# A change to a kernel

A Trainium2 kernel in raw Bass. Each change is traced through the code before it is run; then its result is given, and at the end why.

## The inputs

From the reference program:

~~~python
D_MODEL = 1024
BATCH = 1
SEQ = 512
DEPTH = 2
DEC_BATCH = 8
DEC_SEQ = 16
PAST_LEN = 256
CHUNK = 64
Q_BLOCK = 128
EPS = 1e-6
FOX_HEADS = 6
FOX_DIM = 64
FOX_W = FOX_HEADS * FOX_DIM
DSA_HEADS = 4
DSA_DIM = 64
DSA_W = DSA_HEADS * DSA_DIM
IDX_HEADS = 8
IDX_DIM = 32
TOPK_MAX = 256
MLA_HEADS = 6
MLA_Q_LORA = 256
MLA_KV_LORA = 128
MLA_NOPE = 64
MLA_ROPE = 32
MLA_V = 64
MLA_W = MLA_HEADS * MLA_V
ROPE_THETA = 10000.0
REL_BUCKETS = 32
REL_MAX_DIST = 128
D_FF = -(-8 * D_MODEL // (3 * 256)) * 256
IN_SPLITS = (FOX_W, FOX_W, FOX_W, FOX_HEADS,
             DSA_W, DSA_DIM, DSA_DIM, IDX_HEADS * IDX_DIM, IDX_DIM, IDX_HEADS,
             MLA_Q_LORA, MLA_KV_LORA, MLA_ROPE)
D_IN = sum(IN_SPLITS)
kernel_name = 'hybrid_streaming_encoder_step'
~~~

The reference program's inputs, by name, type and shape:

~~~text
x_prompt: float32 [1, 512, 1024]
x_sample: float32 [8, 16, 1024]
cache_fox_k: float32 [2, 8, 256, 6, 64]
cache_fox_v: float32 [2, 8, 256, 6, 64]
cache_fox_logf: float32 [2, 8, 256, 6]
cache_dsa_k: float32 [2, 8, 256, 64]
cache_dsa_v: float32 [2, 8, 256, 64]
cache_idx_k: float32 [2, 8, 256, 32]
cache_mla_ckv: float32 [2, 8, 256, 128]
cache_mla_kpe: float32 [2, 8, 256, 32]
rel_bias: float32 [32, 4]
norm_mix: float32 [2, 1024]
w_in: float32 [2, 1024, 2254]
fox_gq: float32 [2, 64]
fox_gk: float32 [2, 64]
fox_bf: float32 [2, 6]
dsa_gq: float32 [2, 64]
dsa_gk: float32 [2, 64]
idx_gk: float32 [2, 32]
mla_gqa: float32 [2, 256]
mla_wqb: float32 [2, 256, 576]
mla_gqn: float32 [2, 64]
mla_gqr: float32 [2, 32]
mla_gkv: float32 [2, 128]
mla_gkr: float32 [2, 32]
mla_wkvb: float32 [2, 128, 768]
mla_gkn: float32 [2, 64]
w_fox_out: float32 [2, 384, 1024]
w_dsa_out: float32 [2, 256, 1024]
w_mla_out: float32 [2, 384, 1024]
w_gate: float32 [2, 1024, 3072]
w_o: float32 [2, 1024, 1024]
norm_ffn: float32 [2, 1024]
w_ffn_in: float32 [2, 1024, 5632]
w_ffn_out: float32 [2, 2816, 1024]
~~~

## The kernel

This version passes the check below. Parts that the changes do not touch are left out, as marked.

~~~python
from contextlib import ExitStack
import concourse.bass as bass
from concourse import mybir
F32 = mybir.dt.float32
F32R = mybir.dt.float32r
BF16 = mybir.dt.bfloat16
ALU = mybir.AluOpType
ACT = mybir.ActivationFunctionType
AX = mybir.AxisListType
P = 128
D, DEPTH, SEQ, DECB, DECT, PAST = 1024, 2, 512, 8, 16, 256
FH, DH, MH, IH = 6, 4, 6, 8
HD, IDM, ROPE = 64, 32, 32
QL, KVL = 256, 128
DFF = 2816
TT = (SEQ + DECB * DECT) // P
PT_TILES = SEQ // P
NTOK = TT * P
HALF = NTOK // 2
KD = D // P
MD = HD + ROPE
EPS = 1e-6
K_PROMPT = min(256, SEQ // 4)
K_SAMPLE = min(256, (PAST + DECT) // 4)
PAD = -K_SAMPLE % 8
NEG, FILL, PICKED, PICK_AT, HUGE = -1e30, -3.0e38, -3.3e38, -3.2e38, 3.0e38
IDX_SCALE = float(IDM) ** -0.5 * float(IH) ** -0.5
GROUPS = [(1158, 384), (1542, 296), (0, 384), (384, 384), (768, 390), (1838, 416)]
FF_GROUPS = [8, 8, 6]
C_IN = 0
C_GATE = C_IN + 4 * len(GROUPS)
C_O = C_GATE + 4 * KD
C_FF = C_O + 8
CHUNKS = C_FF + sum(3 * k for k in FF_GROUPS)
# ... lines 35 to 40 left out
NCONST = _at
# ... lines 42 to 46 left out
NMASK = _at
# ... lines 48 to 53 left out
NGAIN = _at
# ... lines 55 to 64 left out
SIDE = [[] for _ in range(N_ITEMS + 4)]
# ... lines 66 to 99 left out
ROOT, ROOT_WIDTHS = {}, []
# ... lines 101 to 106 left out
RSLOT = 4
class Signal:
    def __init__(self, sem, per_layer=0, credit=0):
        self.sem, self.per_layer, self.credit = sem, per_layer, credit
    def at(self, layer, n):
        return layer * self.per_layer + (self.credit + n)
def build_program(nc, io):
    ctx = ExitStack()
    with ctx:
        def sig(name, per_layer=0, credit=0):
            return Signal(ctx.enter_context(nc.semaphore(name)), per_layer, credit)
# ... lines 118 to 122 left out
        def place(name, shape, off, dt=F32):
            return nc.alloc_sbuf_tensor_at(name, shape, dt, offset=off)
        r0 = take(2 * KD * NTOK * 4)
        r1 = take(2 * KD * NTOK * 4)
# ... lines 127 to 140 left out
        r_s = take(12800)
# ... lines 142 to 150 left out
        h_hi = place("h_hi", [P, KD, NTOK], r0, F32R)
        h_lo = place("h_lo", [P, KD, NTOK], r0 + KD * NTOK * 4, F32R)
# ... lines 153 to 180 left out
        x_sb = place("x_sb", [P, TT, D], r_x)
        raw = [place(f"raw{k}", [P, 1024], r_w + 4096 * k) for k in range(2)]
        w_hi = [place(f"w_hi{k}", [P, 1024], r_w + 8192 + 4096 * k, F32R) for k in range(2)]
        w_lo = [place(f"w_lo{k}", [P, 1024], r_w + 16384 + 4096 * k, F32R) for k in range(2)]
        consts = place("consts", [P, NCONST], r_c)
        masks = place("masks", [P, NMASK], r_masks, BF16)
        masks_f32 = place("masks_f32", [P, NMASK], r1)
        gains = place("gains", [P, NGAIN], r_g)
        gcol = place("gcol", [P, 5], r_gc)
        xn = place("xn", [P, 2, D], r_s)
# ... lines 191 to 223 left out
        wqb = place("wqb", [P, 2, 576], r_wqb)
# ... lines 225 to 270 left out
        ktbd = place("ktbd", [P, 2, PAST], r_qa + 2048)
# ... lines 272 to 279 stand in the diff
        mhalf = place("mhalf", [P, 18], r_sm + 64)
        lnss = place("lnss", [P, 8], r_sm + 160)
        lnr = place("lnr", [P, 8], r_sm + 192)
        eps = place("eps", [P, 1], r_sm + 224)
# ... lines 284 to 292 left out
        ps = ctx.enter_context(nc.psum_tensor("ps", [P, 8, 512], F32))
        ident = cst("ident")
        STORED = 16 * TT
        chunk_landed = [sig(f"chunk_landed{k}", 16 * CHUNKS // 2) for k in range(2)]
        hi_made, lo_made, w_used = sig("hi_made", CHUNKS), sig("lo_made", CHUNKS, 2), sig("w_used", CHUNKS, 2)
        const_in, tab_in, tab_done, tab_out, tab_saved = (
# ... lines 299 to 305 stand in the diff
        row_groups = len(GROUPS) + 2 + 2 * len(FF_GROUPS)
        tile_done, proj_out = sig("tile_done", row_groups * (TT - 1)), sig("proj_out", len(GROUPS) * TT)
        x_added = sig("x_added", (2 + 2 * len(FF_GROUPS)) * TT, TT)
        y_done, mix_ready = sig("y_done", 2 * KD), sig("mix_ready", KD)
        gate_ready, y_used = sig("gate_ready", 3 * KD, 3), sig("y_used", 3 * KD, 3)
        silu_ready, act_ready = sig("silu_ready", DFF // P, 2), sig("act_ready", DFF // P, 2)
        sq_sum, sq_root = (sig(n, len(ROOT_WIDTHS)) for n in ("sq_sum", "sq_root"))
        it_scores, it_max, it_exp, it_sum, it_hi, it_norm, it_tr, it_pt, it_pv, it_out = (
            sig(n, N_ITEMS) for n in ("it_scores", "it_max", "it_exp", "it_sum", "it_hi", "it_norm", "it_tr", "it_pt", "it_pv", "it_out"))
        tp_done, tp_out = sig("tp_done", JOBS), sig("tp_out", JOBS)
        dsa_ready, fox_ready, latent_ready = (sig(n, TT) for n in ("dsa_ready", "fox_ready", "latent_ready"))
        heads_ready, keys_ready = sig("heads_ready", TT), sig("keys_ready", DECB)
        lf_abs, lf_log = sig("lf_abs", 1), sig("lf_log", 3)
# ... lines 319 to 325 stand in the diff
        ix_done, ix_relu, ix_dec = (sig(n, DECB) for n in ("ix_done", "ix_relu", "ix_dec"))
# ... lines 327 to 333 stand in the diff
        def cols_bcast(ap, n):
# ... lines 335 to 352 left out
        SCALE = {"fox": HD ** -0.5, "mla": MD ** -0.5, "dsa": HD ** -0.5}
        y_rows = [io["y_prompt"].rearrange("b (t p) d -> (b t) p d", p=P)[t, :, :] for t in range(PT_TILES)]
        y_rows.append(io["y_sample"].rearrange("b s d -> (b s) d"))
        x_rows = [io["x_prompt"].rearrange("b (t p) d -> (b t) p d", p=P)[t, :, :] for t in range(PT_TILES)]
        x_rows.append(io["x_sample"].rearrange("b s d -> (b s) d"))
        def out_rows(name, layer, t):
            if t < PT_TILES:
                a = io["p_" + name]
# ... lines 361 to 402 stand in the diff
                def all_past(name):
                    return io["cache_" + name][L].rearrange("b (j p) n -> p b j n", p=P)
# ... lines 405 to 416 stand in the diff
                            at = lambda off, ap: bass.AP(tensor=rows.tensor, offset=h * P * NTOK + off, ap=ap)
                            sp.dma_start(bias[:, h, :], at(P - 1, [[NTOK - 1, P], [1, 512]])).then_inc(bias_in.sem, 16)
                            r = slice(h * DECT, (h + 1) * DECT)
                            sp.dma_start(biasd[r, 0:PAST], at(PAST - 1, [[NTOK - 1, DECT], [1, PAST]])).then_inc(bias_in.sem, 16)
                            sp.dma_start(biasd[r, PAST:PAST + P].rearrange("p (b t) -> p b t", t=DECT),
                                         at(SEQ - 1, [[NTOK - 1, DECT], [0, DECB], [1, DECT]])).then_inc(bias_in.sem, 16)
# ... lines 423 to 461 left out
                for b in range(DECB):
                    if b >= 2:
                        sp.wait_ge(tp_done.sem, tp_done.at(L, JOB["mlas_latent", b - 2] + 1))
                        own_wait(sp, sp_tick)
                    sp.dma_start(ckvc[b % 2][:, :, :], past("mla_ckv", b)).then_inc(ckvc_in[b % 2].sem, 16)
                sp.wait_ge(tp_done.sem, tp_done.at(L, JOB["mlas_turn", DECB - 1] + 2))
                own_wait(sp, sp_tick)
                sp.dma_start(dk_past[:, :, :, :], all_past("dsa_k")).then_inc(dkv_in.sem, 16)
# ... lines 470 to 476 stand in the diff
                sp.wait_ge(store_fox.sem, store_fox.at(L, STORED * 3))
                own_wait(sp, sp_tick)
                sp.wait_ge(store_dsa.sem, store_dsa.at(L, STORED * 3))
                own_wait(sp, sp_tick)
                sp.wait_ge(it_pv.sem, it_pv.at(L, N_ITEMS))
                own_wait(sp, sp_tick)
                sp.wait_ge(y_out.sem, y_out.at(L, 0))
                own_wait(sp, sp_tick)
# ... lines 485 to 489 left out
                sp.wait_ge(mix_ready.sem, mix_ready.at(L, KD))
                own_wait(sp, sp_tick)
                sp.dma_start(gnorm[:, :], io["norms"][2 * L + 1].partition_broadcast(P)).then_inc(gnorm_in.sem, 16)
                rest = (CHUNKS - C_O - 2) // 2
                with sp.Fori(0, rest) as i:
                    for k in range(2):
                        chunk(C_O + 2 + 2 * i + k, k)
# ... lines 497 to 531 stand in the diff
                        if first:
                            bank_free(t)
                        for kk in range(2):
                            for n, (w, x) in enumerate(w_of(slot)):
                                mm = pe.matmul(ps[:, (bank0 + t) % 8, 0:width], x_pair[x][:, k0 + kk, t * P:(t + 1) * P],
                                               w[:, kk * width:(kk + 1) * width],
                                               start=first and kk == 0 and n == 0, stop=last and kk == 1 and n == 2)
                        if last and t < TT - 1:
                            mm.then_inc(tile_done.sem, 1)
                    mm.then_inc(w_used.sem, 1)
                h_pair, mix_pair, act_pair = (h_hi, h_lo), (mix_hi, mix_lo), (act_hi, act_lo)
                def column_tile(pair, slot, w0, nk, x_pair):
                    for kk in range(nk):
                        for n, (w, x) in enumerate(w_of(slot)):
                            for half in range(2):
                                mm = pe.matmul(ps[:, 2 * pair + half, 0:HALF],
                                               w[:, (w0 + kk) * P:(w0 + kk + 1) * P],
# ... lines 549 to 561 stand in the diff
                    return 6 + j % 2
                def moved(j):
                    pe.wait_ge(tp_out.sem, tp_out.at(L, j))
                    own_wait(pe, pe_tick)
                def transposes(j, blocks):
                    bank = bank_of(j)
                    own_wait(pe, pe_tick)
                    for n, src in enumerate(blocks):
                        rows, cols = src.shape[0], src.shape[-1]
                        last = pe.transpose(ps[0:cols, bank, n * P:n * P + rows], src, cst("ident", 0, rows, rows))
# ... lines 572 to 574 left out
                def scores(i):
                    kind, h, t, rows, blocks, width = item_shape(i)
# ... lines 577 to 583 left out
                    if kind in ("fox", "mla"):
                        kd = HD + 1 if kind == "fox" else MD
                        pe.matmul(out, qt[0:kd, h, t * P:(t + 1) * P], kt[0:kd, h, 0:width], start=True, stop=False)
                        mm = pe.matmul(ps[:, bank, t * P:width], msk("eye"), msk("causal" if kind == "fox" else "chunk"),
# ... lines 588 to 823 left out
                def mix_bank_free(n):
                    if n in (0, 2, 4):
                        pe.wait_ge(y_used.sem, y_used.at(L, 3 * KD - 2 + n // 2))
                    if n == 6:
                        pe.wait_ge(gate_ready.sem, gate_ready.at(L, 3 * KD))
                    if n >= 8:
                        pe.wait_ge(x_added.sem, x_added.at(L, n - 7))
                for og in range(2):
                    for k in range(4):
                        if og == 0:
# ... lines 834 to 840 stand in the diff
                    added = 2 * TT * (q + 1)
                    own_wait(pe, pe_tick)
                    with pe.Fori(0, nk // 2) as i:
                        for r in range(2):
                            c, jg = c0 + 4 * i + 2 * r, j0 + 2 * i + r
                            for u, used in ((0, silu_ready), (1, act_ready)):
                                pe.wait_ge(lo_made.sem, lo_made.at(L, c + u + 1))
# ... lines 848 to 852 left out
                    def act_bank_free(n):
# ... lines 854 to 857 left out
                        if n >= 8:
                            pe.wait_ge(x_added.sem, x_added.at(L, added + n - 7))
                    for og in range(2):
                        for k in range(nk // 2):
                            if og == 0 and k == nk // 2 - 1:
                                pe.wait_ge(act_ready.sem, act_ready.at(L, j0))
                                own_wait(pe, pe_tick)
# ... lines 865 to 871 stand in the diff
                return act.activation(dst, src, ACT.Copy, scale=scale)
# ... lines 873 to 881 stand in the diff
                    copy(w_hi[slot][:, 0:width], raw[slot][:, 0:width]).then_inc(hi_made.sem, 1)
                def landed_count(c, slot):
                    return (c - slot) // 2 + 1 if isinstance(c, int) else c_half[0]
                c_half = [None]
                def hi_loop(half, c, slot):
                    c_half[0] = half + 1
# ... lines 888 to 895 stand in the diff
                                       accum_out=lnss[:, t:t + 1]).then_inc(ln_sum.sem, 1)
                    for t in range(3):
                        mean_square(t)
                    for j in range(2 * TT):
# ... lines 900 to 917 stand in the diff
                            act.wait_ge(lf_log.sem, lf_log.at(L, 1))
                            act.activation(lf_t[:, 3], lf_t[:, 2], ACT.Ln, bias=1.0).then_inc(lf_log.sem, 1)
                    for t in range(TT):
                        if t < TT - 1:
# ... lines 922 to 928 stand in the diff
                def heads_out(dst, n, kd, t, h0, scale=1.0):
                    return lambda b: copy(dst[0:kd, h0:h0 + n, t * P:t * P + P], b[0:kd, 0:n * P].rearrange("p (h c) -> p h c", h=n), scale)
                def as_blocks(b, n, rows=P):
                    return b[0:rows, 0:n * P].rearrange("p (k c) -> p k c", k=n)
                def exp(i):
                    kind, h, t, rows, blocks, width = item_shape(i)
# ... lines 935 to 938 left out
                    src = probs if kind[0:3] == "dsa" else ps
# ... lines 940 to 948 left out
                def normalise(i):
                    _, _, _, rows, blocks, width = item_shape(i)
# ... lines 951 to 1077 left out
                with act.Fori(0, KD // 2) as i:
                    for r in range(2):
                        n, c, half = 2 * i + r, C_GATE + 8 * i + 4 * r, C_GATE // 2 + 4 * i + 2 * r
# ... lines 1081 to 1093 left out
                for q, nk in enumerate(FF_GROUPS):
                    with act.Fori(0, nk // 2) as i:
                        for r in range(2):
                            c, jg, half = c0 + 4 * i + 2 * r, j0 + 2 * i + r, c0 // 2 + 2 * i + r
# ... lines 1098 to 1103 left out
                    if nk // 2 % 2 == 0:
                        with act.Fori(0, 2) as og:
                            for k in range(nk // 2):
                                hi_loop(c0 // 2 + nk // 4 * og + (k + 1) // 2, c0 + nk // 2 * og + k + 1, (k + 1) % 2)
                    else:
# ... lines 1109 to 1115 stand in the diff
            pool.drain()
            pool.memset(eps[:, :], EPS)
# ... lines 1118 to 1124 stand in the diff
                pool.drain()
                pool.memset(zd[:, :, :], 0.0)
                pool.drain()
                pool.memset(qz[:, :, :, :], 0.0).then_inc(fills_made.sem, 1)
                pool.drain()
                def norm_roots(q):
                    for t in range(TT):
                        pool.wait_ge(ln_sum.sem, ln_sum.at(L, TT * q + t + 1))
                        pool.tensor_tensor(lnss[:, t:t + 1], lnss[:, t:t + 1], eps[:, 0:1], ALU.add)
                        pool.drain()
                        pool.tensor_tensor(lnr[:, t:t + 1], lnss[:, t:t + 1], mhalf[:, 0:1], ALU.pow).then_inc(ln_root.sem, 1)
                norm_roots(0)
# ... lines 1137 to 1143 stand in the diff
                    if n == ROOT["mlas_keys", 0]:
                        pool.wait_ge(tp_done.sem, tp_done.at(L, JOB["mla_latent", TT - 1] + 1))
                        pool.wait_ge(store_mla.sem, store_mla.at(L, 2 * STORED))
                        own_wait(pool, pool_tick)
                        pool.memset(qzm[:, :, :, :], 0.0).then_inc(fills_made.sem, 1)
                        pool.drain()
# ... lines 1150 to 1166 stand in the diff
                def lo(c, slot, width=1024):
                    dve.wait_ge(hi_made.sem, hi_made.at(L, c + 1))
                    dve.tensor_tensor(w_lo[slot][:, 0:width], raw[slot][:, 0:width],
                                                   w_hi[slot][:, 0:width].bitcast(F32), ALU.subtract).then_inc(lo_made.sem, 1)
                def norm(q):
                    def rest(t):
                        for half in range(2):
# ... lines 1174 to 1180 stand in the diff
                        dve.wait_ge(ln_root.sem, ln_root.at(L, TT * q + t + 1))
                        if t >= 2:
                            dve.wait_ge(ln_tr.sem, ln_tr.at(L, 2 * TT * q + 2 * t - 2))
                        dve.scalar_tensor_tensor(xn[:, t % 2, :], x_sb[:, t, :], lnr[:, t:t + 1], gnorm[:, :], ALU.mult, ALU.mult).then_inc(ln_xn.sem, 1)
# ... lines 1185 to 1190 stand in the diff
                def roots_of(part, spans):
                    for a, b, k in spans:
                        v = ssq[:, ROOT[part] % RSLOT, a:b]
                        last = dve.tensor_scalar(v, v, k, EPS, ALU.mult, ALU.add)
                    last.then_inc(sq_sum.sem, 1)
# ... lines 1196 to 1202 left out
                def rope(dst, src, n, t):
                    a, b = ropet[:, 0, 0:n, :], ropet[:, 1, 0:n, :]
                    half = ROPE // 2
# ... lines 1206 to 1240 left out
                def latent_sums(t):
                    if t == 0:
                        dve.wait_ge(proj_out.sem, proj_out.at(L, 6 * TT))
                    for n, (a, b, g) in enumerate(LATENT):
                        last = dve.tensor_tensor_reduce(sq_a[:, a:b], p_m[:, t, a:b], p_m[:, t, a:b], 1.0 / (b - a), EPS,
                                                        ALU.mult, ALU.add, ssq[:, ROOT["latent", t] % RSLOT, n:n + 1])
                    step(last.then_inc(sq_sum.sem, 1))
                def latent_norm(t):
                    rooted(("latent", t))
                    for n, (a, b, g) in enumerate(LATENT):
                        last = dve.scalar_tensor_tensor(p_m[:, t, a:b], p_m[:, t, a:b], root_of(("latent", t), n, n + 1), gn(g), ALU.mult, ALU.mult)
# ... lines 1252 to 1265 stand in the diff
                        if first <= c < first + TT:
                            sums(c - first)
                    if c == 23:
                        dve.wait_ge(proj_out.sem, proj_out.at(L, 5 * TT))
                        step(dve.tensor_tensor(z, p_v[:, :, FH * HD:FH * HD + FH], rows_bcast(gn("fbf"), TT), ALU.add))
                        dve.scalar_tensor_tensor(az, z, -1.0, z, ALU.mult, ALU.max).then_inc(lf_abs.sem, 1)
                mul(expd[:, :, :], cols_bcast(p_i[:, TT - 1, 288:296], DECT), rows_bcast(cst("delta"), IH)).then_inc(weights_ready.sem, 1)
# ... lines 1273 to 1279 stand in the diff
                dve.wait_ge(ik_in.sem, ik_in.at(L, 16))
                dve.wait_ge(tp_out.sem, tp_out.at(L, JOB["dsa", TT - 1] + 2))
                for b in range(DECB):
# ... lines 1283 to 1285 left out
                    elif b == 0:
                        dve.wait_ge(fills_made.sem, fills_made.at(L, 1))
# ... lines 1288 to 1290 left out
                    src = ik_past[:, b, :, :]
                    src = bass.AP(tensor=src.tensor, offset=src.offset, ap=[list(src.ap[0]), [IDM, 2], [0, 4], [1, IDM]])
                    dve.tensor_copy(ikrep_past[:, s, :, :, :], src).then_inc(zi_ready.sem, 1)
                    if b == 1:
                        dve.wait_ge(tp_out.sem, tp_out.at(L, JOB["weights", 0] + 1))
                        for m in range(DECB):
                            last = dve.tensor_scalar(wz[:, m, DECT * m:DECT * m + DECT], cst("delta"), w8[:, m:m + 1], None, ALU.mult)
# ... lines 1298 to 1455 left out
                def add_rows(og, index, c, bank0):
                    for t in range(TT):
                        if t < TT - 1:
                            dve.wait_ge(tile_done.sem, tile_done.at(L, index + t + 1))
                        else:
                            dve.wait_ge(w_used.sem, w_used.at(L, c + 1))
                        x = x_sb[:, t, bass.ds(og * 512, 512)]
                        dve.tensor_tensor(x, x, ps[:, (bank0 + t) % 8, :], ALU.add).then_inc(x_added.sem, 1)
                dve.wait_ge(x_in.sem, x_in.at(L, 16 * TT))
                own_wait(dve, dve_tick)
                for og in range(2):
# ... lines 1467 to 1473 stand in the diff
                    with dve.Fori(0, nk // 2) as i:
                        for r in range(2):
                            c, j = c0 + 4 * i + 2 * r, 2 * i + r
                            lo(c + 1, 1)
                            lo(c + 2, 0)
                            dve.wait_ge(silu_ready.sem, silu_ready.at(L, j0 + j + 1))
                            dve.wait_ge(w_used.sem, w_used.at(L, c + 2))
# ... lines 1481 to 1483 left out
                            dve.drain()
                            dve.tensor_tensor(act_lo[:, j, :], ff_act[:, :], act_hi[:, j, :].bitcast(F32), ALU.subtract).then_inc(act_ready.sem, 1)
                    c0, j0 = c0 + 2 * nk, j0 + nk
                    for og in range(2):
                        for k in range(nk // 2):
                            c = c0 + nk // 2 * og + k + 1
                            if c < CHUNKS:
                                lo(c, c % 2)
# ... lines 1492 to 1498 stand in the diff
    p, c = np.arange(P)[:, None], np.arange(P)[None, :]
    t = p % DECT
    u = np.arange(240)[None, :] - 112
    own = (u >= 0) & (u < DECT)
    pos = np.concatenate([np.arange(SEQ), PAST + np.tile(np.arange(DECT), DECB)]).reshape(TT, P)
    half = ROPE // 2
# ... lines 1505 to 1518 left out
    consts, masks = (np.concatenate([np.broadcast_to(tables[n], (P, w)).astype(f) for n, (_, w) in names.items()], 1)
# ... lines 1520 to 1524 left out
    onehot = (np.arange(32)[:, None] == bucket[None, :]).astype(f)
# ... lines 1526 to 1531 left out
        for a, width in widths:
# ... lines 1533 to 1536 left out
    def column(c, mat, n):
        w[:, c] = mat[:, :, P * n:P * (n + 1)].reshape(DEPTH, KD, P, P).transpose(0, 2, 1, 3).reshape(DEPTH, P, 1024)
# ... lines 1539 to 1562 left out
def kernel(**inputs):
    import numpy as np
    import concourse.bacc as bacc
    from concourse.bass_utils import run_bass_kernel_spmd
# ... lines 1567 to 1575 stand in the diff
        "mla_wqb": i["mla_wqb"], "mla_wkvb": i["mla_wkvb"],
        "cache_fox_k": flat(i["cache_fox_k"]), "cache_fox_v": flat(i["cache_fox_v"]), "cache_fox_logf": i["cache_fox_logf"],
# ... lines 1578 to 1585 stand in the diff
        io[n] = nc.dram_tensor(f"out_{n}", shape, F32, kind="ExternalOutput").ap()
    io["bias_rows"] = nc.dram_tensor("bias_rows", (DH, P, NTOK), F32, kind="Internal").ap()
    io["h_parts"] = nc.dram_tensor("h_parts", (2, P, KD, NTOK), F32, kind="Internal").ap()
    build_program(nc, io)
    r = run_bass_kernel_spmd(nc, [{f"in_{n}": a for n, a in arrays.items()}], core_ids=[0])
    return tuple(r.results[0][f"out_{n}"] for n, _ in OUTPUTS)
~~~

## The check

Each version is built for the chip and then run in the instruction-level simulator with its race detector on. The run must end, and the outputs must be finite and agree with the reference within bounds. A version can fail by a data race, a semaphore race, a deadlock, NaN or inf, wrong values, a read of memory that it has not written, or a refusal by the build. The simulator fills memory that was never written with NaN and refuses most reads of bytes that still belong to an earlier tile.

## Change 1, to the kernel above

~~~diff
--- before.py
+++ after.py
@@ -272,8 +272,8 @@
         bvrep = place("bvrep", [P, 2, 2, 2, HD], r_qa + 4096)
         bvrep_new = place("bvrep_new", [P, 2, HD], r_qa + 6144)
         onehot = place("onehot", [32, NTOK], r_s)
-        relb = place("relb", [32, DH], r_s + NTOK * 4)
-        bvec = place("bvec", [DH, NTOK], r1 + 8192)
+        relb = place("relb", [32, DH, P], r_s + NTOK * 4)
+        bvec = place("bvec", [P, DH, NTOK], r1 + 8192)
         ssq = place("ssq", [P, RSLOT, 18], r_ss)
         rsq = place("rsq", [P, RSLOT, 18], r_rs)
         mx = place("mx", [P, 3, 4], r_sm)
@@ -299,7 +299,7 @@
             sig(n) for n in ("const_in", "tab_in", "tab_done", "tab_out", "tab_saved"))
         masks_in, masks_made = sig("masks_in"), sig("masks_made")
         x0_in, const_made = sig("x0_in"), sig("const_made")
-        gains_in, gcol_made, fills_made = sig("gains_in", 16 * 13), sig("gcol_made", 1), sig("fills_made", 3)
+        gains_in, gcol_made, fills_made = sig("gains_in", 16 * 4), sig("gcol_made", 1), sig("fills_made", 3)
         gnorm_in, x_in, y_out = sig("gnorm_in", 16 * 2), sig("x_in", 16 * TT), sig("y_out", 16 * TT, 16 * TT)
         ln_sum, ln_root, ln_xn = (sig(n, 2 * TT) for n in ("ln_sum", "ln_root", "ln_xn"))
         ln_tr, ln_hi, ln_lo = (sig(n, 4 * TT) for n in ("ln_tr", "ln_hi", "ln_lo"))
@@ -319,7 +319,7 @@
         kc_in, vc_in, ckvc_in = ([sig(f"{n}{k}", m * DECB // 2) for k in range(2)] for n, m in
                                  (("kc_in", 32), ("vc_in", 16), ("ckvc_in", 16)))
         ik_in, kpe_in, dkv_in = sig("ik_in", 16), sig("kpe_in", 16), sig("dkv_in", 32)
-        h_saved, h_in = sig("h_saved", 32), sig("h_in", 32)
+        h_saved, h_in = sig("h_saved", 32 * KD), sig("h_in", 32)
         qz_ready, qzm_ready, zd_ready, bv_ready, keys_copied = (
             sig(n, DECB) for n in ("qz_ready", "qzm_ready", "zd_ready", "bv_ready", "keys_copied"))
         zi_ready, weights_ready, wz_ready = sig("zi_ready", DECB), sig("weights_ready", 1), sig("wz_ready", 1)
@@ -327,7 +327,6 @@
         ix_used, sdec_made = sig("ix_used", len(IX_JOBS)), sig("sdec_made", 1)
         pen_ready, bias_in = sig("pen_ready", PT_TILES), sig("bias_in", 16 * 3 * DH)
         store_fox, store_mla, store_dsa = sig("store_fox", 3 * STORED), sig("store_mla", 2 * STORED), sig("store_dsa", 3 * STORED)
-        layer_end = sig("layer_end", 5)
         dve_tick, pe_tick, pool_tick, sp_tick = (sig(n) for n in ("dve_tick", "pe_tick", "pool_tick", "sp_tick"))
         def rows_bcast(ap, n):
             return bass.AP(tensor=ap.tensor, offset=ap.offset, ap=[list(ap.ap[0]), [0, n]] + [list(x) for x in ap.ap[1:]])
@@ -361,42 +360,36 @@
                 return a[layer, 0, t * P:(t + 1) * P]
             a = io["s_" + name]
             return a.rearrange("l b s h d -> l (b s) h d")[layer] if len(a.shape) == 5 else a.rearrange("l b s d -> l (b s) d")[layer]
+        def norm_bank(q, j):
+            return 2 + j % 3 if q else (6 + j % 3) % 8
         block = ctx.enter_context(nc.Block())
         def own_wait(eng, tick):
             eng.sem_inc(tick.sem, 1)
-        def end_layer(eng, layer):
-            eng.sem_inc(layer_end.sem, 1)
-            eng.wait_ge(layer_end.sem, layer_end.at(layer, 5))
-            own_wait(eng, sp_tick)
         @block.sync
         def _(sp):
             sp.dma_start(onehot[:, :], io["onehot"]).then_inc(tab_in.sem, 16)
-            sp.dma_start(relb[:, :], io["rel_bias"]).then_inc(tab_in.sem, 16)
+            sp.dma_start(relb[:, :, :], io["rel_bias"]).then_inc(tab_in.sem, 16)
             for t in range(TT):
                 sp.dma_start(x_sb[:, t, :], x_rows[t]).then_inc(x0_in.sem, 16)
             sp.dma_start(gnorm[:, :], io["norms"][0].partition_broadcast(P)).then_inc(gnorm_in.sem, 16)
             sp.dma_start(consts[:, :], io["consts"]).then_inc(const_in.sem, 16)
-            sp.dma_start(masks_f32[:, :], io["masks"]).then_inc(masks_in.sem, 16)
-            sp.wait_ge(tab_out.sem, 1)
-            sp.dma_start(io["bias_rows"], rows_bcast(bvec[:, :], P)).then_inc(tab_saved.sem, 16)
-            sp.wait_ge(x0_in.sem, 16 * TT)
-            for t in range(TT):
-                sp.dma_start(y_rows[t], x_sb[:, t, :]).then_inc(y_out.sem, 16)
-            with sp.Fori(0, DEPTH) as L:
-                def chunk(c, slot, width=1024):
-                    sp.wait_ge(lo_made.sem, lo_made.at(L, c - 1))
+            for L in range(DEPTH):
+                def chunk(c, slot, width=1024, layer=L):
+                    sp.wait_ge(lo_made.sem, lo_made.at(layer, c - 1))
                     own_wait(sp, sp_tick)
-                    sp.dma_start(raw[slot][:, 0:width], io["weights"][L, c, :, 0:width]).then_inc(chunk_landed[slot].sem, 16)
-                chunk(0, 0, 2 * GROUPS[0][1])
-                chunk(1, 1, 2 * GROUPS[0][1])
-                for dst, src in ((gains[:, :], io["gains"][L].partition_broadcast(P)),
-                                 (gcol[0:HD, 0:1], io["fox_gq"][L]), (gcol[HD:P, 0:1], io["fox_gq"][L]),
-                                 (gcol[0:HD, 1:2], io["dsa_gq"][L]), (gcol[HD:P, 1:2], io["dsa_gq"][L]),
-                                 (gcol[0:HD, 2:3], io["mla_gqn"][L]),
-                                 (gcol[0:HD, 3:4], io["mla_gkn"][L]), (gcol[HD:P, 3:4], io["mla_gkn"][L]),
-                                 (gcol[0:HD, 4:5], io["mla_gqn"][L]), (gcol[HD:P, 4:5], io["mla_gqn"][L]),
+                    sp.dma_start(raw[slot][:, 0:width], io["weights"][layer, c, :, 0:width]).then_inc(chunk_landed[slot].sem, 16)
+                def store_x():
+                    for t in range(TT):
+                        sp.dma_start(y_rows[t], x_sb[:, t, :]).then_inc(y_out.sem, 16)
+                if L == 0:
+                    chunk(0, 0, 2 * GROUPS[0][1])
+                    chunk(1, 1, 2 * GROUPS[0][1])
+                    sp.dma_start(masks_f32[:, :], io["masks"]).then_inc(masks_in.sem, 16)
+                    sp.wait_ge(x0_in.sem, 16 * TT)
+                    store_x()
+                for dst, src in ((gains[:, :], io["gains"][L].partition_broadcast(P)), (gcol[:, :], io["gcol"][L]),
                                  (wkv[:, :, :].rearrange("p h d -> p (h d)"), io["mla_wkvb"][L]),
-                                 (wqb[:, 0, :], io["mla_wqb"][L, 0:P]), (wqb[:, 1, :], io["mla_wqb"][L, P:2 * P])):
+                                 (wqb[:, :, :], io["mla_wqb"][L].rearrange("(k p) n -> p k n", p=P))):
                     sp.dma_start(dst, src).then_inc(gains_in.sem, 16)
                 def past(name, b):
                     return io["cache_" + name][L, b].rearrange("(j p) n -> p j n", p=P)
@@ -405,12 +398,17 @@
                 for c in range(2, C_GATE):
                     chunk(c, c % 2, 2 * GROUPS[c // 4][1])
                     if c == 3:
+                        if L == 0:
+                            sp.wait_ge(tab_out.sem, 1)
+                            own_wait(sp, sp_tick)
+                            sp.dma_start(io["bias_rows"].rearrange("h p n -> p h n"), bvec[:, :, :]).then_inc(tab_saved.sem, 16)
                         sp.dma_start(ik_past[:, :, :, :], all_past("idx_k")).then_inc(ik_in.sem, 16)
                         sp.wait_ge(ln_lo.sem, ln_lo.at(L, 2 * TT))
                         own_wait(sp, sp_tick)
-                        sp.dma_start(io["h_parts"][0], h_hi[:, :, :].bitcast(F32)).then_inc(h_saved.sem, 16)
-                        sp.dma_start(io["h_parts"][1], h_lo[:, :, :].bitcast(F32)).then_inc(h_saved.sem, 16)
-                    if c == 7:
+                    if 3 <= c < 3 + KD:
+                        sp.dma_start(io["h_parts"][0, :, c - 3], h_hi[:, c - 3, :].bitcast(F32)).then_inc(h_saved.sem, 16)
+                        sp.dma_start(io["h_parts"][1, :, c - 3], h_lo[:, c - 3, :].bitcast(F32)).then_inc(h_saved.sem, 16)
+                    if c == 12:
                         sp.wait_ge(tab_saved.sem, 16)
                         rows = io["bias_rows"]
                         for h in range(DH):
@@ -470,7 +468,7 @@
                 sp.dma_start(dv_past[:, :, :, :], all_past("dsa_v")).then_inc(dkv_in.sem, 16)
                 sp.wait_ge(it_pv.sem, it_pv.at(L, I_DSA))
                 own_wait(sp, sp_tick)
-                sp.wait_ge(h_saved.sem, h_saved.at(L, 32))
+                sp.wait_ge(h_saved.sem, h_saved.at(L, 32 * KD))
                 own_wait(sp, sp_tick)
                 sp.dma_start(h_hi[:, :, :].bitcast(F32), io["h_parts"][0]).then_inc(h_in.sem, 16)
                 sp.dma_start(h_lo[:, :, :].bitcast(F32), io["h_parts"][1]).then_inc(h_in.sem, 16)
@@ -497,35 +495,37 @@
                 sp.wait_ge(ln_xn.sem, ln_xn.at(L, 2 * TT))
                 own_wait(sp, sp_tick)
                 sp.dma_start(gnorm[:, :], io["norms"][2 * L + 2].partition_broadcast(P)).then_inc(gnorm_in.sem, 16)
+                if L + 1 < DEPTH:
+                    chunk(0, 0, 2 * GROUPS[0][1], L + 1)
+                    chunk(1, 1, 2 * GROUPS[0][1], L + 1)
                 sp.wait_ge(x_added.sem, x_added.at(L, 8 * TT))
                 own_wait(sp, sp_tick)
-                for t in range(TT):
-                    sp.dma_start(y_rows[t], x_sb[:, t, :]).then_inc(y_out.sem, 16)
+                store_x()
                 sp.wait_ge(store_mla.sem, store_mla.at(L, STORED * 2))
                 own_wait(sp, sp_tick)
-                end_layer(sp, L)
             sp.wait_ge(y_out.sem, 16 * TT * (DEPTH + 1))
             sp.wait_ge(gnorm_in.sem, 16 * (2 * DEPTH + 1))
         @block.tensor
         def _(pe):
+            pe.sem_inc(w_used.sem, w_used.credit)
             pe.wait_ge(tab_in.sem, 32)
-            pe.matmul(ps[0:DH, 0, 0:512], relb[:, :], onehot[:, 0:512], start=True, stop=True)
-            pe.matmul(ps[0:DH, 1, 0:128], relb[:, :], onehot[:, 512:640], start=True, stop=True).then_inc(tab_done.sem, 1)
-            pe.sem_inc(w_used.sem, w_used.credit)
+            for h in range(DH):
+                for half in range(2):
+                    mm = pe.matmul(ps[:, 2 * h + half, 0:HALF], relb[:, h, :], onehot[:, half * HALF:(half + 1) * HALF], start=True, stop=True)
+            mm.then_inc(tab_done.sem, 1)
             pe.wait_ge(const_in.sem, 16)
             w_of = lambda slot: ((w_hi[slot], 0), (w_hi[slot], 1), (w_lo[slot], 0))
-            with pe.Fori(0, DEPTH) as L:
-                def norm_transposes(q):
-                    for t in range(TT):
-                        pe.wait_ge(ln_xn.sem, ln_xn.at(L, TT * q + t + 1))
-                        for half in range(2):
-                            j = 2 * t + half
-                            if j >= 3:
-                                pe.wait_ge(ln_lo.sem, ln_lo.at(L, 2 * TT * q + j - 2))
-                            for k in range(4):
-                                last = pe.transpose(ps[:, 5 + j % 3, k * P:(k + 1) * P],
-                                                    xn[:, t % 2, (4 * half + k) * P:(4 * half + k + 1) * P], ident)
-                            last.then_inc(ln_tr.sem, 1)
+            for L in range(DEPTH):
+                def norm_transposes(q, t):
+                    pe.wait_ge(ln_xn.sem, ln_xn.at(L, TT * q + t + 1))
+                    for half in range(2):
+                        j = 2 * t + half
+                        if j >= 3:
+                            pe.wait_ge(ln_lo.sem, ln_lo.at(L, 2 * TT * q + j - 2))
+                        for k in range(4):
+                            last = pe.transpose(ps[:, norm_bank(q, j), k * P:(k + 1) * P],
+                                                xn[:, t % 2, (4 * half + k) * P:(4 * half + k + 1) * P], ident)
+                        last.then_inc(ln_tr.sem, 1)
                 def row_chunk(c, slot, width, x_pair, k0, first, last, bank0, bank_free):
                     pe.wait_ge(lo_made.sem, lo_made.at(L, c + 1))
                     for t in range(TT):
@@ -549,13 +549,19 @@
                                                x_pair[x][:, kk, half * HALF:(half + 1) * HALF],
                                                start=kk == 0 and n == 0, stop=kk == nk - 1 and n == 2)
                     return mm
-                norm_transposes(0)
-                pe.wait_ge(ln_lo.sem, ln_lo.at(L, 2 * TT))
+                norm_transposes(0, 0)
+                norm_transposes(0, 1)
+                def proj_bank_free(n):
+                    if n < TT:
+                        if n + 2 < TT:
+                            norm_transposes(0, n + 2)
+                        pe.wait_ge(ln_lo.sem, ln_lo.at(L, 2 * n + 2))
+                    if n >= 8:
+                        pe.wait_ge(proj_out.sem, proj_out.at(L, n - 7))
                 for g, (_, width) in enumerate(GROUPS):
                     for k in range(4):
                         c = 4 * g + k
-                        row_chunk(c, c % 2, width, h_pair, 2 * k, k == 0, k == 3, TT * g,
-                                  lambda t: pe.wait_ge(proj_out.sem, proj_out.at(L, TT * g + t - 7)) if TT * g + t >= 8 else None)
+                        row_chunk(c, c % 2, width, h_pair, 2 * k, k == 0, k == 3, TT * g + 1, lambda t: proj_bank_free(TT * g + t))
                 def bank_of(j):
                     if j >= 2:
                         pe.wait_ge(tp_out.sem, tp_out.at(L, j - 1))
@@ -834,7 +840,8 @@
                             pe.wait_ge(mix_ready.sem, mix_ready.at(L, 2 * k + 2))
                         row_chunk(C_O + 4 * og + k, k % 2, 512, mix_pair, 2 * k, k == 0, k == 3, TT * og,
                                   lambda t: mix_bank_free(TT * og + t))
-                norm_transposes(1)
+                for t in range(TT):
+                    norm_transposes(1, t)
                 pe.wait_ge(ln_lo.sem, ln_lo.at(L, 4 * TT))
                 c0, j0 = C_FF, 0
                 for q, nk in enumerate(FF_GROUPS):
@@ -865,7 +872,6 @@
                             row_chunk(c0 + nk // 2 * og + k, (nk // 2 * og + k) % 2, 512, act_pair, 2 * k, k == 0, k == nk // 2 - 1,
                                       2 * q + TT * og, lambda t: act_bank_free(TT * og + t))
                     c0 += nk
-                end_layer(pe, L)
         @block.scalar
         def _(act):
             def copy(dst, src, scale=1.0):
@@ -873,9 +879,7 @@
             act.sem_inc(gate_ready.sem, gate_ready.credit)
             act.sem_inc(silu_ready.sem, silu_ready.credit)
             act.wait_ge(x0_in.sem, 16 * TT)
-            act.wait_ge(masks_in.sem, 16)
-            copy(masks[:, :], masks_f32[:, :]).then_inc(masks_made.sem, 1)
-            with act.Fori(0, DEPTH) as L:
+            for L in range(DEPTH):
                 def hi(c, slot, width=1024):
                     act.wait_ge(chunk_landed[slot].sem, chunk_landed[slot].at(L, 16 * landed_count(c, slot)))
                     act.wait_ge(w_used.sem, w_used.at(L, c - 1))
@@ -888,8 +892,8 @@
                     hi(c, slot)
                 def norm_hi(q):
                     def mean_square(t):
-                        if q:
-                            act.wait_ge(x_added.sem, x_added.at(L, TT + t + 1))
+                        if q or L:
+                            act.wait_ge(x_added.sem, x_added.at(L, TT + t + 1 if q else t + 1 - TT))
                         if t:
                             act.wait_ge(ln_sum.sem, ln_sum.at(L, TT * q + t))
                         act.activation(x_squares[:, :], x_sb[:, t, :], ACT.Square, scale=D ** -0.5,
@@ -900,18 +904,24 @@
                         act.wait_ge(ln_tr.sem, ln_tr.at(L, 2 * TT * q + j + 1))
                         t, half = j // 2, j % 2
                         copy(h_hi[:, 4 * half:4 * half + 4, t * P:(t + 1) * P],
-                             ps[:, 5 + j % 3, :].rearrange("p (k n) -> p k n", k=4)).then_inc(ln_hi.sem, 1)
+                             ps[:, norm_bank(q, j), :].rearrange("p (k n) -> p k n", k=4)).then_inc(ln_hi.sem, 1)
                         if half and t + 3 < TT:
                             mean_square(t + 3)
+                        if q == 0 and j == 3:
+                            hi(1, 1, 2 * GROUPS[0][1])
+                hi(0, 0, 2 * GROUPS[0][1])
                 norm_hi(0)
-                hi(0, 0, 2 * GROUPS[0][1])
+                if L == 0:
+                    act.wait_ge(masks_in.sem, 16)
+                    copy(masks[:, :], masks_f32[:, :]).then_inc(masks_made.sem, 1)
                 act.wait_ge(y_out.sem, y_out.at(L, 0))
                 proj = [lambda t: p_d[:, t, :], lambda t: p_i[:, t, :], lambda t: p_qk[:, t, 0:384],
                         lambda t: p_qk[:, t, 384:768], lambda t: p_v[:, t, :], lambda t: p_m[:, t, :]]
                 for g, (_, width) in enumerate(GROUPS):
                     for k in range(4):
                         c = 4 * g + k + 1
-                        hi(c, c % 2, 2 * GROUPS[c // 4][1] if c < C_GATE else 1024)
+                        if c > 1:
+                            hi(c, c % 2, 2 * GROUPS[c // 4][1] if c < C_GATE else 1024)
                         if c == 23:
                             act.wait_ge(lf_abs.sem, lf_abs.at(L, 1))
                             act.activation(lf_t[:, 2], lf_t[:, 1], ACT.Exp, scale=-1.0).then_inc(lf_log.sem, 1)
@@ -922,7 +932,7 @@
                             act.wait_ge(tile_done.sem, tile_done.at(L, 4 * g + t + 1))
                         else:
                             act.wait_ge(w_used.sem, w_used.at(L, 4 * g + 4))
-                        copy(proj[g](t), ps[:, (TT * g + t) % 8, 0:width]).then_inc(proj_out.sem, 1)
+                        copy(proj[g](t), ps[:, (TT * g + t + 1) % 8, 0:width]).then_inc(proj_out.sem, 1)
                 def move(j, make):
                     act.wait_ge(tp_done.sem, tp_done.at(L, j + 1))
                     make(ps[:, 6 + j % 2, :]).then_inc(tp_out.sem, 1)
@@ -1109,7 +1119,6 @@
                         for c in range(c0 + 1, min(c0 + nk + 1, CHUNKS)):
                             hi(c, c % 2)
                     c0 += nk
-                end_layer(act, L)
         @block.gpsimd
         def _(pool):
             pool.memset(mhalf[:, :], -0.5)
@@ -1118,7 +1127,9 @@
             pool.drain()
             pool.memset(gcol[HD:MD, 2:3], SCALE["mla"]).then_inc(const_made.sem, 1)
             pool.wait_ge(const_made.sem, 1)
-            with pool.Fori(0, DEPTH) as L:
+            for L in range(DEPTH):
+                if L:
+                    pool.wait_ge(w_used.sem, w_used.at(L, 0))
                 pool.memset(wz[:, :, :], 0.0)
                 pool.drain()
                 pool.memset(zi[:, :, :], 0.0)
@@ -1137,7 +1148,7 @@
                 for n, width in enumerate(ROOT_WIDTHS):
                     if n == 2 * TT:
                         pool.wait_ge(w_used.sem, w_used.at(L, C_GATE))
-                        pool.wait_ge(h_saved.sem, h_saved.at(L, 32))
+                        pool.wait_ge(h_saved.sem, h_saved.at(L, 32 * KD))
                         own_wait(pool, pool_tick)
                         pool.memset(qt[HD:HD + 1, :, :], 1.0).then_inc(fills_made.sem, 1)
                         pool.drain()
@@ -1150,17 +1161,17 @@
                     pool.wait_ge(sq_sum.sem, sq_sum.at(L, n + 1))
                     pool.tensor_tensor(rsq[:, n % RSLOT, 0:width], ssq[:, n % RSLOT, 0:width], mhalf[:, 0:width], ALU.pow).then_inc(sq_root.sem, 1)
                 norm_roots(1)
-                end_layer(pool, L)
         @block.vector
         def _(dve):
             for s in (lo_made, y_used, act_ready, x_added):
                 dve.sem_inc(s.sem, s.credit)
             dve.wait_ge(tab_done.sem, 1)
-            dve.tensor_copy(bvec[:, 0:512], ps[0:DH, 0, 0:512])
-            dve.tensor_copy(bvec[:, 512:640], ps[0:DH, 1, 0:128]).then_inc(tab_out.sem, 1)
+            for h in range(DH):
+                last = dve.tensor_copy(bvec[:, h, :].rearrange("p (a b) -> p a b", a=2), ps[:, 2 * h:2 * h + 2, 0:HALF])
+            last.then_inc(tab_out.sem, 1)
             dve.wait_ge(x0_in.sem, 16 * TT)
             dve.wait_ge(const_made.sem, 1)
-            with dve.Fori(0, DEPTH) as L:
+            for L in range(DEPTH):
                 def step(ins):
                     dve.drain()
                     return ins
@@ -1174,7 +1185,7 @@
                             j = 2 * t + half
                             dve.wait_ge(ln_hi.sem, ln_hi.at(L, 2 * TT * q + j + 1))
                             dst = slice(4 * half, 4 * half + 4), slice(t * P, (t + 1) * P)
-                            dve.tensor_tensor(h_lo[:, dst[0], dst[1]], ps[:, 5 + j % 3, :].rearrange("p (k n) -> p k n", k=4),
+                            dve.tensor_tensor(h_lo[:, dst[0], dst[1]], ps[:, norm_bank(q, j), :].rearrange("p (k n) -> p k n", k=4),
                                                          h_hi[:, dst[0], dst[1]].bitcast(F32), ALU.subtract).then_inc(ln_lo.sem, 1)
                     dve.wait_ge(gnorm_in.sem, gnorm_in.at(L, 16 * (q + 1)))
                     for t in range(TT):
@@ -1185,6 +1196,7 @@
                         if t:
                             rest(t - 1)
                     rest(TT - 1)
+                lo(0, 0, 2 * GROUPS[0][1])
                 norm(0)
                 def mul(dst, a, b):
                     return dve.tensor_tensor(dst, a, b, ALU.mult)
@@ -1252,14 +1264,15 @@
                     step(last)
                     rope(kpe[:, t:t + 1, :], p_m[:, t:t + 1, QL + KVL:QL + KVL + ROPE], 1, t).then_inc(latent_ready.sem, 1)
                     dve.drain()
-                lo(0, 0, 2 * GROUPS[0][1])
-                dve.wait_ge(gains_in.sem, gains_in.at(L, 16 * 13))
+                lo(1, 1, 2 * GROUPS[0][1])
+                dve.wait_ge(gains_in.sem, gains_in.at(L, 16 * 4))
                 dve.tensor_scalar(gcol[:, 0:1], gcol[:, 0:1], SCALE["fox"], None, ALU.mult)
                 dve.scalar_tensor_tensor(gcol[0:HD, 2:3], gcol[0:HD, 2:3], SCALE["mla"], gcol[0:HD, 3:4], ALU.mult, ALU.mult)
                 dve.scalar_tensor_tensor(gcol[:, 4:5], gcol[:, 4:5], SCALE["mla"], gcol[:, 3:4], ALU.mult, ALU.mult).then_inc(gcol_made.sem, 1)
                 z, az = lf_t[:, 0], lf_t[:, 1]
                 for c in range(1, C_GATE + 1):
-                    lo(c, c % 2, 2 * GROUPS[c // 4][1] if c < C_GATE else 1024)
+                    if c > 1:
+                        lo(c, c % 2, 2 * GROUPS[c // 4][1] if c < C_GATE else 1024)
                     for first, sums, norm_rows in ((9, dsa_sums, dsa_norm), (17, fox_sums, fox_norm)):
                         if first < c <= first + TT:
                             norm_rows(c - first - 1)
@@ -1273,7 +1286,7 @@
                 dve.wait_ge(lf_log.sem, lf_log.at(L, 2))
                 dve.scalar_tensor_tensor(logf[:, :, :], z, 0.0, lf_t[:, 3], ALU.min, ALU.subtract).then_inc(lf_log.sem, 1)
                 dve.wait_ge(w_used.sem, w_used.at(L, C_GATE))
-                dve.wait_ge(h_saved.sem, h_saved.at(L, 32))
+                dve.wait_ge(h_saved.sem, h_saved.at(L, 32 * KD))
                 for t in range(TT):
                     k = p_qk[:, t, 384:768].rearrange("p (h d) -> p h d", d=HD)
                     mul(fk_aug[:, t, :, 0:HD] if t < PT_TILES else k, k, rows_bcast(gn("fgk"), FH)).then_inc(fox_ready.sem, 1)
@@ -1467,7 +1480,6 @@
                     for k in range(4):
                         lo(C_O + 4 * og + k + 1, (k + 1) % 2)
                     add_rows(og, 4 * len(GROUPS) + 4 * og, C_O + 4 * og + 3, TT * og)
-                dve.wait_ge(x_added.sem, x_added.at(L, 2 * TT))
                 norm(1)
                 c0, j0, d0 = C_FF, 0, 4 * len(GROUPS) + 8
                 for q, nk in enumerate(FF_GROUPS):
@@ -1492,7 +1504,6 @@
                         add_rows(og, d0 + 4 * og, c0 + nk // 2 * (og + 1) - 1, 2 * q + TT * og)
                     c0, d0 = c0 + nk, d0 + 8
                 dve.wait_ge(x_added.sem, x_added.at(L, 8 * TT))
-                end_layer(dve, L)
 def shape_constants():
     import numpy as np
     f = np.float32
@@ -1567,9 +1578,8 @@
     i = {k: np.ascontiguousarray(v) for k, v in inputs.items()}
     consts, masks, onehot = shape_constants()
     flat = lambda a: a.reshape(DEPTH, DECB, PAST, -1)
-    column = lambda a: a.reshape(DEPTH, -1, 1)
     arrays = {
-        "x_prompt": i["x_prompt"], "x_sample": i["x_sample"], "consts": consts, "masks": masks, "onehot": onehot, "rel_bias": i["rel_bias"],
+        "x_prompt": i["x_prompt"], "x_sample": i["x_sample"], "consts": consts, "masks": masks, "onehot": onehot, "rel_bias": np.repeat(i["rel_bias"][:, :, None], P, 2),
         "weights": lay_out_weights(i),
         "gains": np.concatenate([i[n] for n in ("mla_gqa", "mla_gkv", "mla_gkr", "mla_gqr", "fox_gk", "dsa_gk", "idx_gk", "fox_bf")], 1),
         "norms": np.concatenate([np.stack([i["norm_mix"], i["norm_ffn"]], 1).reshape(2 * DEPTH, D), np.zeros((1, D), np.float32)]),
@@ -1578,8 +1588,9 @@
         "cache_dsa_k": i["cache_dsa_k"], "cache_dsa_v": i["cache_dsa_v"], "cache_idx_k": i["cache_idx_k"],
         "cache_mla_ckv": i["cache_mla_ckv"], "cache_mla_kpe": i["cache_mla_kpe"],
     }
-    for n in ("fox_gq", "dsa_gq", "mla_gqn", "mla_gkn"):
-        arrays[n] = column(i[n])
+    twice = lambda n: np.concatenate([i[n], i[n]], 1)
+    pad = np.full((DEPTH, HD), MD ** -0.5, np.float32)
+    arrays["gcol"] = np.stack([twice("fox_gq"), twice("dsa_gq"), np.concatenate([i["mla_gqn"], pad], 1), twice("mla_gkn"), twice("mla_gqn")], 2)
     nc = bacc.Bacc("TRN2", target_bir_lowering=False, num_devices=1, dynamic_dma_scratch_size=512)
     io = {n: nc.dram_tensor(f"in_{n}", a.shape, F32, kind="ExternalInput").ap() for n, a in arrays.items()}
     for n, shape in OUTPUTS:
~~~

### Trace

1. The hunks, in order.
- `relb` becomes [32, DH, P] in `r_s`; `bvec` becomes [P, DH, NTOK] at `r1 + 8192`.
- `gains_in` drops to 64 per layer, `h_saved` rises to 256, `layer_end` goes.
- `norm_bank` replaces `5 + j % 3`; `end_layer` goes.
- SP: layers unrolled, chunks 0 and 1 prefetched for the next layer, one DMA each for `gcol` and `wqb`, the `bias_rows` store moved to c == 3, the `h_parts` stores split over c = 3..10, the `tab_saved` wait moved to c == 12.
- PE: eight bias matmuls, norm transposes interleaved with chunk 0, projection banks shifted by one.
- ACT: `hi(0)` and `hi(1)` earlier, masks copy later, x wait for L > 0.
- Pool: a `w_used` wait for L > 0.
- DVE: wider `bvec` copies, `lo(0)` before `norm(0)`, the `x_added` wait before `norm(1)` removed.
- Host: repeated `rel_bias`, stacked `gcol`.

2. Bias table. `relb[:, h, :]` is 32 x 128 and the right side 32 x 320, so each output is 128 x 320 fp32, 1280 bytes in one bank; h = 0..3 fills banks 0..7. `relb` spans 2560..4608 of `r_s`, below `xn`, where `xn` takes 0..8191. Does `xn` overwrite it too early? DVE runs `dve.wait_ge(tab_done.sem, 1)` before any `xn` write, and the Trainium skill states that matmuls complete in program order, so the last increment covers all eight reads. Closed. Host shape [32, 4, 128] matches.

3. Those eight banks against the transposes. PE writes banks 6, 7, 0 only after `ln_xn` reaches 1. DVE produces that after the `bvec` copies on its strict FIFO queue. Closed.

4. `bvec` lifetime. The region grows from 2560 to 10240 bytes, r1 + 8192 to r1 + 18432. Its DMA read is confirmed by `sp.wait_ge(tab_saved.sem, 16)`, formerly at c == 7, now after chunk 12 is issued. The projection copy of group 2 follows chunk 11 and is no longer ordered behind that wait. Whether its destination lies in the region depends on placements left out, so this stays undecided.

5. `h_saved`. c = 3..10 covers c - 3 = 0..7, two DMAs each: 16 x 16 = 256 = 32 * KD. The `ln_lo` wait for 2 * TT = 10 at c == 3 precedes the first store. All three printed waits use 32 * KD. Closed.

6. Chunk prefetch. `chunk(0, ..., L + 1)` waits for lo_made at CHUNKS + 2 - 1 = CHUNKS + 1, which includes credit 2, so lo of chunks 0..CHUNKS - 2 is done and raw slot 0 is free. Chunk 1 waits for CHUNKS + 2, all of them. `hi(0)` at layer 1 waits for w_used at CHUNKS + 1, so PE has finished chunk CHUNKS - 2 in slot 0. Closed.

7. First trip through the start. Can `lo(0)` ahead of `norm(0)` hang? SP issues chunk 0 on the credit of `lo_made`; ACT runs `hi(0)` before `norm_hi(0)` with w_used >= 1 from PE's first instruction; DVE then finishes `lo(0)`. PE transposes t = 0 and 1, enters chunk 0, and `proj_bank_free(0)` transposes t = 2, needing ln_lo 2 and 3. DVE writes `xn` for t = 2 after ln_tr 2, then `rest(1)`; ACT supplies ln_hi 3 and 4, then `hi(1)` at j == 3, with w_used >= 2 from credit. Trips 3 and 4 repeat this. At n = 4 PE waits for ln_lo 10. No cycle.

8. Projection banks. n = 0..4 use banks 1..5, apart from 6, 7, 0. n = 5, 6, 7 use 6, 7, 0 after ln_lo 10. n = 8 uses bank 1 after proj_out 1; the last, n = 29, uses bank 6 after proj_out 22, and n = 21 used bank 6. ACT reads `(TT * g + t + 1) % 8`, matching. Second norm: banks 2, 3, 4 were read by the first `add_rows`, which precedes `ln_xn` of that norm. Closed.

9. Layer turn without the barrier. ACT's x wait at layer 1, t = 0, is x_added at 40 + 5 - 4 = 41: 36 adds after credit 5, the 36th being the last row group's t = 0. For t = 4 it is 45, all. SP waits for x_added at 45 before the layer 1 parameter DMAs, so earlier readers reached through the DVE chain are behind. Pool waits for every w_used. Closed for the printed lines.

10. The `gcol` load. Four DMAs in the tuple give 64, matching `16 * 4`. Host columns are 128 rows each, column 2 being 64 gains and 64 values of `MD ** -0.5`; the shape [DEPTH, 128, 5] fits. The values are right. Who else writes `gcol`?

11. Pool still runs, as an unchanged line, `pool.memset(gcol[HD:MD, 2:3], SCALE["mla"]).then_inc(const_made.sem, 1)`. That is partitions 64..95, bytes 8..11 of the row. The removed DMAs wrote column 2 only at `gcol[0:HD, 2:3]`, so they missed those bytes. The new one, `(gcol[:, :], io["gcol"][L])`, writes all 128 partitions and all five columns, so both write the same 32 words.

12. Does anything order the two at L = 0? SP's waits before the DMA, from the block's top:
- `lo_made.at(0, -1)` = 1 and `lo_made.at(0, 0)` = 2, both met by DVE's credit `sem_inc`, issued before `dve.wait_ge(const_made.sem, 1)`;
- `x0_in` >= 80, raised by SP's own DMAs.
The `own_wait` lines only increment a tick. No wait on `const_made` or on any Pool increment stands there, and the `tab_out` wait now comes only at c == 3, after the DMA. Pool does not wait on `gains_in` before its memset either. The whole SP path to that DMA is printed, so no left-out line can supply an order.

13. Would equal values excuse it? Both write 96 ** -0.5, so the result would probably be right, and the memset would usually land far earlier than a DMA behind the x loads. But timing is no semaphore order; the two engines run independently and the Trainium skill calls unsynchronised concurrent access to one memory a hazard. The check runs a race detector, and a write against a write with no order is what it reports. At L = 1 the pair is ordered, because DVE waits for `const_made` and SP waits for later DVE adds.

14. Weighing. The unordered pair on `gcol[64:96, 2]`, Pool's memset against the full-tile DMA in layer 0, exists on every schedule and is met at the start. Step 4 is a possible second race that the printed lines do not settle. Counts, banks, prefetch and start-up hold. The forecast is a data race on `gcol`.

Verdict before the run: it fails with a data race (chance of passing: 13 in 100).

### Result

The version failed with a data race.

~~~text
RaceCondition: Single-core race (core 0)
WRITE(gcol_87) without proper synchronization with prior op WRITE(gcol_87) which is Pool instruction #7, but this WRITE is only synchronized with Pool instructions through #4. The current op is SDMA packets on HWDGE queue of SP (qSPDynamicHW) engines 0,1,2,3,4,5,6,7,8,9,10,11,12,13,14,15 (#18 on engine 0).
Prior Instruction I-15709 :  PL Memset out=[dt.float32@gcol_87_set+322:[[5, 32], [1, 1]]] mode=Const constant=1037108716  update:S[const_made]++1
Current Instruction I-190 :  SP DMACopy out=[dt.float32@gcol_87_set:[[5, 128], [1, 5]]] in=[dt.float32@in_gcol_set:[[5, 128], [1, 5]]] queue=qSPDynamicHW mode=Copy oob_is_err=True cce_op=AluOpType.bypass single_packet=False ant_dge_precooked=True  update:S[gains_in]+=16
~~~

## Trying a fix

Steps 11 and 12 found this: Pool instruction #7, the const_made memset of 32 words at offset 322 (64 * 5 + 2), is unordered with SP's 128-by-5 gcol DMA I-190. Host `pad` already supplies those words, so the memset goes and the eps memset signals const_made.

~~~diff
--- before.py
+++ after.py
@@ -1124,7 +1124,5 @@
             pool.memset(mhalf[:, :], -0.5)
             pool.drain()
-            pool.memset(eps[:, :], EPS)
-            pool.drain()
-            pool.memset(gcol[HD:MD, 2:3], SCALE["mla"]).then_inc(const_made.sem, 1)
+            pool.memset(eps[:, :], EPS).then_inc(const_made.sem, 1)
             pool.wait_ge(const_made.sem, 1)
             for L in range(DEPTH):
~~~

With the memset gone, the DMA alone fills rows 64..95 of column 2, and DVE scales only rows 0..63 there. The count of const_made stays 1, and the drain before the eps memset still covers mhalf. The remaining risk is a hidden race: the bvec lifetime of step 4, or readers of gcol at the layer turn, which rest on left-out lines. A pass is likely. Chance of passing: 80 in 100.

The patched version failed with a data race.

~~~text
PsumBankConflict: PSUM bank conflict (core 0): Activation READ(ps) and the earlier PE WRITE(ps) both use PSUM bank 6, partitions 0-31, and nothing orders them: the earlier instruction is PE instruction #770 and engine Activation is only synchronized with PE instructions through #768. Two engines may not access one 2048-byte PSUM bank within the same 32-partition quadrant at the same time, reads included and whether or not their bytes overlap (here partitions 0-127 on PE and 0-127 on Activation): the bank is one single-ported RAM per partition and the hardware does not arbitrate. On trn2 the NEFF runs to completion and NRT reports TRAINIUM_NC_ERROR_TYPE_PSUM_COLLISION (NRT_EXEC_COMPLETED_WITH_ERR, code 1004), a colliding read can return corrupted data and a colliding Activation or DVE write is mostly dropped; measured for every pairing of a PE write, an Activation read or write and a DVE read or write in one block, clean across quadrants and across banks. Order the two with a semaphore wait, or put them on different banks. (neuron-cc's scheduler fences such pairs, in a pass concourse 
~~~

### A second try, on top of the first

The `gcol` race no longer shows; a fault that it hid now does. ACT's read of bank 6 follows PE only through #768, while PE's #770 wrote that bank. The new `TT * g + 1` sends the last projection, n = 29, to bank 30 % 8 = 6; before, it was bank 5. ACT reads it after `w_used` 24. PE then takes `bank_of(0)`, also 6, where only j >= 2 waits; #770 is likely one of that job's transposes. ACT issues `hi(21)` after proj_out 25, and PE's chunk 21 waits for its `lo_made`, so reads through n = 24 are covered. Bank 7, last used by n = 22, is therefore safe. A repair must order job 0 after proj_out 30. A wait after the projection loop does so and keeps the shift that separates early projections from banks 6, 7 and 0.

~~~diff
--- before.py
+++ after.py
@@ -563,4 +563,5 @@
                         c = 4 * g + k
                         row_chunk(c, c % 2, width, h_pair, 2 * k, k == 0, k == 3, TT * g + 1, lambda t: proj_bank_free(TT * g + t))
+                pe.wait_ge(proj_out.sem, proj_out.at(L, len(GROUPS) * TT))
                 def bank_of(j):
                     if j >= 2:
~~~

`proj_out` reaches 30 per layer, so the wait can be met and follows ACT's last projection read before bank 6 is rewritten. ACT's copies need `hi(24)` first, hence chunk 24; a deadlock would need its left-out issue to depend on PE's first jobs, which is unlikely. The `bvec` lifetime of step 4 and the layer turn remain possible hidden races. A pass is more likely than not. Chance of passing: 77 in 100.

The patched version passed the check.

The pass confirms both causes: neither race is reported, and the wait hangs in neither layer. The patched version was not run on a chip. The two patches cure the faults. PE gives up overlapping its next work with ACT's last projection copies. "A repair must order job 0 after proj_out 30" is too strong: another bank for n = 29 would do. Both the reading of #770 as a transpose of job 0 and chunk 24's issue rested on left-out lines.

## Why change 1 failed

Two writes to the same bytes need an order between them, whatever their values: the first report names such a pair. Before the change the narrow load `gcol[0:HD, 2:3]` and the start-up memset touched disjoint rows, so none was needed.

The second rule is also in its report, and in the Trainium skill's PSUM page: two engines may not use one bank in the same 32-partition quadrant unordered. The unshifted banks kept the last group's tiles in banks 1 to 5, away from `6 + j % 2`.

On a chip (not run), the first pair should lose nothing: `MD ** -0.5` and the memset constant are the same fp32 word, and no printed line changes those words between the two writes. The second pair is a real bank collision if the accesses coincide.

The trace in hindsight. The forecast was right about the race on `gcol`, which steps 11 and 12 decided. It missed a second fault. Step 8 closed too early: it checked the last projection against the earlier user of its bank, n = 21, but not against the next user, the transposes after the projection loop. `bank_of` waits for nothing at j = 0. Step 14's statement that the banks hold is false for the same reason. The second run reports the conflict on bank 6, and the patched version passes with one more wait.

Recounted: 16 × 16 = 256 for `h_saved`, 40 + 5 - 4 = 41 for the layer 1 wait, bank 6 for n = 29. Step 13's equal values hold to the bit.

Step 12 finds no Pool increment that SP waits on; the message credits order through Pool #4, whose source is not printed, but it stops short of the memset. Step 4 rested on left-out placements. The patched version keeps the `bvec` store and the wait at c == 12 and passes, so the simulator found no such race there; the chip is not settled by that.

To carry over. When several narrow loads become one load of the whole tile, list every other writer of the bytes newly covered, start-up memsets included, and find what orders each one against the load; equal values do not satisfy the race detector. When a bank rotation is shifted, check the last users against the next phase's first users as well as the first against the phase before.
